# A change to a kernel

A Trainium2 kernel in raw Bass. Each change is traced through the code before it is run; then its result is given, and at the end why.

## The inputs

From the reference program:

~~~python
D_MODEL = 1024
BATCH = 1
SEQ = 256
DEPTH = 1
N_HEADS = 8
QK_NOPE_DIM = 64
QK_ROPE_DIM = 32
V_HEAD_DIM = 64
Q_LORA_RANK = 256
KV_LORA_RANK = 128
ATTN_WIDTH = N_HEADS * V_HEAD_DIM
CONV_WIDTH = 512
CONV_K = 3
N_BRANCH = 2
BRANCH_WIDTH = 512
D_FF = 2816
N_SUB = 3
ROPE_THETA = 10000.0
Q_BLOCK = 128
EPS = 1e-6
IN_COLS = Q_LORA_RANK + KV_LORA_RANK + QK_ROPE_DIM + 3 * CONV_WIDTH + N_BRANCH * D_MODEL
GRID_W = 64
HEAD_DIM_A = 128
N_Q_HEADS_A = 8
N_KV_HEADS_A = 2
HEAD_DIM_B = 64
N_HEADS_PER_DIL = 4
DIL_PAIRS = ((128, 1), (512, 4), (2048, 16))
N_HEADS_B = N_HEADS_PER_DIL * len(DIL_PAIRS)
BAND_BLOCK = 64
N_REL_BUCKETS = 32
REL_MAX_DIST = 1024
D_FF_2 = 4 * D_MODEL
D_PLE = 256
NORM_EPS = 1e-6
NEG_INF = -1e30
SPLIT_SIZES = (
    N_Q_HEADS_A * HEAD_DIM_A,
    N_KV_HEADS_A * HEAD_DIM_A,
    N_KV_HEADS_A * HEAD_DIM_A,
    N_HEADS_B * HEAD_DIM_B,
    N_HEADS_B * HEAD_DIM_B,
    N_HEADS_B * HEAD_DIM_B,
    D_MODEL,
    D_MODEL,
)
def setup_inputs(seed=0):
    out = dict(first_inputs(seed))
    for name, value in second_inputs(seed + 1).items():
        if name != "x":
            out[name + "_2"] = value
    return out
def setup_inputs(seed=0):
    import zlib
    import numpy as np
    out = dict(_drawn_inputs(seed))
    spreads = {}
    factors = {'b_ada': 2.871,
     'q_a_norm': 8.0,
     'kv_a_norm': 8.0,
     'q_norm_nope': 8.0,
     'k_norm_nope': 8.0,
     'q_norm_rope': 8.0,
     'k_norm_rope': 8.0,
     'norm_mix_g_2': 7.644,
     'b_gate_2': 21.684,
     'q_norm_g_2': 8.0,
     'k_norm_g_2': 8.0,
     'norm_ple_g_2': 200.0,
     'norm_mlp_g_2': 5.835,
     'p_2': 3.428,
     'w_ple_gate_2': 4.888,
     'w_ple_2': 3.437}
    for name, (base, spread) in spreads.items():
        noise = np.random.default_rng([zlib.crc32(name.encode()), seed]).standard_normal(out[name].shape)
        drawn = base * np.exp(spread * noise) if base else spread * noise
        out[name] = __import__('jax').numpy.asarray(drawn.astype(out[name].dtype))
    for name, factor in factors.items():
        out[name] = (out[name] * factor).astype(out[name].dtype)
    return out
~~~

## The kernel

This version passes the check below. Parts that the changes do not touch are left out, as marked.

~~~python
from contextlib import ExitStack
import concourse.bass as bass
from concourse import mybir
F32 = mybir.dt.float32
F32R = mybir.dt.float32r
I32 = mybir.dt.int32
ALU = mybir.AluOpType
ACT = mybir.ActivationFunctionType
AX = mybir.AxisListType
P = 128
S = 256
T = S // P
D = 1024
KD = D // P
N = 512
EPS = 1e-6
UNIT = 4 * N
SLOTS = 3
D_FF = 2816
FG = 256
GROUPS = D_FF // FG
D_FF_2 = 4096
GROUPS_2 = D_FF_2 // N
# ... lines 24 to 31 left out
HB, DB, NG = 4, 64, 3
A_SCALE = float(DA) ** -0.5
B_SCALE = float(DB) ** -0.5
ZB = NG * HB * DB
# ... lines 36 to 38 left out
RUN = 2 * P
# ... lines 40 to 43 left out
PAIRS = KD
ADA_FIRST = 2 * KD
# ... lines 46 to 51 stand in the diff
PIECES = (0, 3, 1, 2)
U_FFN = (0, 59)
# ... lines 54 to 56 left out
U_WOB, U_WOA, U_WO2, U_FF, U_PLE, U_PGATE = 114, 115, 119, 123, 153, 156
# ... lines 58 to 84 left out
def build(nc, A, out):
    ctx = ExitStack()
    with ctx:
        def sb(name, shape, dt=F32):
            return ctx.enter_context(nc.sbuf_tensor(name, shape, dt))
        signals = {}
        def sig(name):
            if name not in signals:
                signals[name] = ctx.enter_context(nc.semaphore(name))
            return signals[name]
        raw = sb("raw", [P, SLOTS, UNIT])
        whi = sb("whi", [P, SLOTS, UNIT], F32R)
        wlo = sb("wlo", [P, SLOTS, UNIT], F32R)
        ada = sb("ada", [P, 3, D])
        x = sb("x", [P, T, D])
        hT = sb("hT", [P, 2, KD, S], F32R)
# ... lines 101 to 132 left out
        silu = shaped(sp.take(T * N), "p (t n) -> p t n", t=T)
        hid = shaped(sp.take(T * N), "p (t n) -> p t n", t=T)
# ... lines 135 to 143 left out
        YP = ctx.enter_context(nc.psum_tensor("YP", [P, 4 * N], F32))
        GP = ctx.enter_context(nc.psum_tensor("GP", [P, 2 * N], F32))
        TP = ctx.enter_context(nc.psum_tensor("TP", [P, 2 * N], F32))
        def bank(ps, n):
            return ps[:, n * N:(n + 1) * N]
        def pair(ps, n=0):
            return ps[:, n * N:(n + 2) * N].rearrange("p (t n) -> p t n", t=2)
# ... lines 151 to 177 left out
        def group_out(i):
            return pair(TP) if isinstance(i, int) and i == 0 else pair(GP)
# ... lines 180 to 182 left out
        w_hi, w_lo, w_used = sig("unit_hi"), sig("unit_lo"), sig("unit_used")
# ... lines 184 to 195 left out
        hT_hi, hT_lo = hT[:, 0], hT[:, 1]
        def two(n0, k):
            hi = bT[:, n0:n0 + k * S].rearrange("p (k s) -> p k s", k=k)
            lo = bT[:, n0 + k * S:n0 + 2 * k * S].rearrange("p (k s) -> p k s", k=k)
            return hi, lo
        hidT = two(0, 4)
# ... lines 202 to 265 left out
        turn = shaped(sp.take(2 * T * 16), "p (u t r) -> p u t r", u=2, t=T)
# ... lines 267 to 367 left out
        def _(pe):
            def passes(out_ap, xT, k, t, slot, at, width, start, stop):
                return passes_of(out_ap, xT, k, t, whi[:, slot, at:at + width], wlo[:, slot, at:at + width], start, stop)
            def passes_of(out_ap, xT, k, t, hi, lo, start, stop):
                tok = slice(t * P, (t + 1) * P)
# ... lines 373 to 378 stand in the diff
                        pe.wait_ge(w_lo, u + k // 4 + 1)
                    if each is not None:
                        pe.wait_ge(sig(each[0]), each[1] + k + 1)
                    for t in range(T):
                        last = passes(outs[t][:, 0:width], xT, k, t, (u + k // 4) % SLOTS, (k % 4) * N, width,
# ... lines 384 to 386 left out
            def rows_unit(v, slot, xT, k0, nk, start, stop, js=(0, 1)):
                pe.wait_ge(w_lo, v + 1)
                for j in js:
                    for t in range(T):
                        for n in range(2):
                            last = passes(bank(YP, 2 * t + n), xT, k0 + j, t, slot, (2 * j + n) * N, N,
                                          start and j == 0, stop and j == 1)
                if 1 in js:
                    last.then_inc(w_used, 1)
# ... lines 396 to 420 left out
            def project_first(phase, u, outs, insert, width=N, ahead=False):
                for t in range(T):
                    if phase == 1:
                        pe.wait_ge(sig("bvec_set"), t + 1)
                    for k in range(KD):
# ... lines 426 to 445 left out
                        if t == T - 1 and k % 4 == 3:
                            last.then_inc(sig("first_up") if ahead and k == KD - 1 else w_used, 1)
# ... lines 448 to 461 left out
            def project_tiles(u, xT, nk, outs, phase=None, at=None):
                for t in range(T):
                    for k in range(nk):
                        if t == 0 and k % 4 == 0:
                            pe.wait_ge(w_lo, u + k // 4 + 1)
                        if t == T - 1 and k == at:
                            turn_tile(phase, 0)
                        last = passes(outs[t], xT, k, t, (u + k // 4) % SLOTS, k % 4 * N, N, k == 0, k == nk - 1)
# ... lines 470 to 477 left out
                last.then_inc(sig("bvec"), 1)
            def swiglu(f, u0):
# ... lines 480 to 511 stand in the diff
                    if k:
                        pe.wait_ge(sig("piece_lo"), FIRST - 1 + k)
                    pe.wait_ge(sig("h0"), k + 1)
                    for i, g in enumerate(PIECES if k == 0 else range(FIRST)):
                        if k == 0 and i < FIRST - 1:
                            pe.wait_ge(sig("piece_lo"), i + 1)
                        elif k == 0:
                            pe.wait_ge(w_lo, 1)
                        elif i == 2:
# ... lines 521 to 523 left out
                        if k == KD - 1 and g == FIRST - 1:
# ... lines 525 to 528 left out
                        if k == KD - 1 and g < FIRST - 1:
                            last.then_inc(sig("first_up"), 1)
                    last.then_inc(w_used, 1)
                def first_turns(i):
                    pe.wait_ge(hid_ready, i + 1)
# ... lines 534 to 538 left out
                def first_rows(i):
                    pe.wait_ge(hidT_ready, i + 1)
                    rows_unit(KD + i, (KD + i) % SLOTS, first_hidT(i), 0, 2, i == 0, False)
                if f == 0:
                    for k in range(KD):
                        first_up(k)
                    first_turns(1)
                    pe.wait_ge(hid_ready, 3)
                    first_rows(0)
                    first_turns(2)
                    first_rows(1)
# ... lines 550 to 568 stand in the diff
                return [bank(ps, 0), bank(ps, 1)]
            Y01, Y23, G01, T01 = ([bank(YP, 0), bank(YP, 1)], [bank(YP, 2), bank(YP, 3)],
                                  halves(GP), halves(TP))
            x_hl = (hT_hi, hT_lo)
            pe.wait_ge(sig("c_loaded"), 16)
            pe.wait_ge(sig("ones_set"), 1)
            for n in range(2):
                last = nc.tensor.matmul(bank(GP, n), ones[0:1, :], c_row[:, n * N:(n + 1) * N], start=True, stop=True)
# ... lines 577 to 653 left out
            def some_chunks(a, b, waits):
                for m in range(a, b):
# ... lines 656 to 662 left out
                    for t in range(T):
                        for at, name, value in waits:
# ... lines 665 to 780 left out
            def class_passes(out_ap, k, t, slot, at, width):
                x_hi, x_lo = [classes(v[:, k, :])[:, t, :] for v in x_hl]
                hi, lo = whi[:, slot, at:at + width], wlo[:, slot, at:at + width]
# ... lines 784 to 830 left out
            def turn_z(r):
# ... lines 832 to 837 left out
                src, at = (zq, 2 * r * P) if r < 4 else (zkv, 0) if r == 4 else (zb, 2 * (r - 5) * P)
# ... lines 839 to 893 left out
            def values_b(s):
# ... lines 895 to 900 left out
                for j, (g, k) in enumerate(((0, 0), (0, 1), (1, t), (2, t))):
                    at = 2 * ZB + (g * HB + h) * DB
# ... lines 903 to 974 left out
            for k in range(KD):
# ... lines 976 to 980 left out
                for t in range(T):
                    last = passes(bank(GP, t), mT2, k, t, (U_WO2 + k // 4) % SLOTS, k % 4 * N, N, k == 0, k == KD - 1)
                if k % 4 == 3:
                    last.then_inc(w_used, 1)
            project_tiles(U_WO2 + 2, mT2, KD, T01, 4, 4)
            hid_ready, hidT_ready, past = sig("hid"), sig("hidT"), 2 * GROUPS
# ... lines 987 to 1005 stand in the diff
            def ff_turn():
                pe.wait_ge(hid_ready, past + 2)
                for k in range(4):
                    for t in range(T):
                        last = nc.tensor.transpose(TP[:, k * S + t * P:k * S + (t + 1) * P],
                                                   hid[:, t, k * P:(k + 1) * P], ident[:, :])
                last.then_inc(sig("hid_turned"), 1)
            def ff_down(c, half, v, slot):
                pe.wait_ge(hidT_ready, c * 2 + (past + half + 1))
                rows_unit(v, slot, hidT, 2 * half, 2, isinstance(c, int) and (c, half) == (0, 0), False)
            project_first(4, U_FF, [bank(TP, 0), bank(TP, 1)], (0, 4))
            ff_up(1, 0, U_FF + 2, (U_FF + 2) % SLOTS, True)
            ff_down(0, 0, U_FF + 3, (U_FF + 3) % SLOTS)
            ff_down(0, 1, U_FF + 4, (U_FF + 4) % SLOTS)
            ff_up(1, 1, U_FF + 5, (U_FF + 5) % SLOTS)
            with pe.Fori(0, 2) as m:
                for r in range(3):
                    v = U_FF + 6 + 4 * r
                    for half in range(2):
                        ff_down(m * 3 + (1 + r), half, m * 12 + (v + half), (v + half) % SLOTS)
                    for half in range(2):
# ... lines 1027 to 1033 stand in the diff
                for k in range(2):
                    last = passes(bank(GP, t), pT, k, t, U_PLE % SLOTS, (2 * k + n) * N, N, k == 0, k == 1)
                if (t, n) == by_half[-1]:
# ... lines 1037 to 1039 left out
            ff_down(GROUPS_2 - 1, 0, U_PLE + 1, (U_PLE + 1) % SLOTS)
            pe.wait_ge(hidT_ready, past + 2 * GROUPS_2)
            pe.wait_ge(sig("ple_copied"), 4)
            last_rows([U_PLE + 2], hidT, 5, 2)
# ... lines 1044 to 1055 left out
        def _(act):
            def hi(q, slot):
# ... lines 1058 to 1061 left out
                nc.scalar.activation(whi[:, slot, :], raw[:, slot, :], ACT.Copy).then_inc(w_hi, 1)
# ... lines 1063 to 1093 left out
            def scaled_hi(name, ready, base, ps, dst, n, gain, first=0):
                for k in range(first, n):
                    act.wait_ge(sig(ready), base + k // 2 + 1)
# ... lines 1097 to 1107 left out
            def copy(dst, src, name):
                nc.scalar.activation(dst, src, ACT.Copy).then_inc(sig(name), 1)
            def bias_copy(g, ps):
                act.wait_ge(sig("bvec"), g + 1)
                n = min(SPAN, RUNS * RUN - g * SPAN)
                copy(bvec[0:HB, g * SPAN:g * SPAN + n], ps[0:HB, 0:n], "bvec_set")
# ... lines 1114 to 1118 left out
            def first_h(k):
# ... lines 1120 to 1122 left out
                                     scale=modA[:, k:k + 1]).then_inc(sig("hy_ready0"), 1)
                act.wait_ge(sig("hy_ready0"), k + 1)
# ... lines 1125 to 1143 stand in the diff
                    if i < FIRST - 1:
                        act.wait_ge(sig("first_up"), i + 1)
                    else:
                        act.wait_ge(w_used, KD)
                    if i >= 2:
                        act.wait_ge(sig("hid"), i - 1)
                    nc.scalar.activation(first_silu[i], first_banks[i][:, :, 0:FG], ACT.Silu).then_inc(sig("silu"), 1)
                def first_hi(i):
                    act.wait_ge(sig("hid_turned"), i + 1)
                    nc.scalar.activation(first_hidT(i)[0], first_turn(i).rearrange("p (k s) -> p k s", k=2),
                                         ACT.Copy).then_inc(sig("hidT_hi"), 1)
                if f == 0:
# ... lines 1156 to 1161 left out
                    first_silu_of(FIRST - 1)
# ... lines 1163 to 1168 left out
                    act.wait_ge(sig("angles"), 1)
                    nc.scalar.activation(ang[:, :, :, :], ang[:, :, :, :], ACT.Sin).then_inc(sig("sines"), 1)
# ... lines 1171 to 1186 stand in the diff
                with act.Fori(6, 8) as i:
                    group(i)
                spread_gate(2 * f)
                with act.Fori(8, GROUPS - 1) as i:
# ... lines 1191 to 1198 stand in the diff
                    hi(*c)
            act.dma_start(c_row, A["c"]).then_inc(sig("c_loaded"), 16)
# ... lines 1201 to 1203 left out
            nc.scalar.activation(nm[:, 0:1], ones[:, 0:1], ACT.Silu)
# ... lines 1205 to 1208 left out
            nc.scalar.activation(c_act[:, :], GP[:, :], ACT.Silu).then_inc(sig("c_act"), 1)
# ... lines 1210 to 1216 left out
            def first_hi_piece(i):
                c = slice(PIECES[i] * N, (PIECES[i] + 1) * N)
                nc.scalar.activation(whi[:, 0, c], raw[:, 0, c], ACT.Copy)\
                    .then_inc(sig("piece_hi") if i < FIRST - 1 else w_hi, 1)
# ... lines 1221 to 1302 left out
            for t in range(T):
# ... lines 1304 to 1309 left out
                nc.scalar.activation(Kn[:, t, :, 0:NOPE], bank(GP, t).rearrange("p (h d) -> p h d", h=H),
                                     ACT.Copy).then_inc(sig("k_in"), 1)
            nc.scalar.activation(Qn[:, :, :, NOPE:QK], TP[:, 0:2 * 256].rearrange("p (t h d) -> p t h d", t=T, h=H),
                                 ACT.Copy).then_inc(sig("q_in"), 1)
# ... lines 1314 to 1325 left out
            nc.scalar.activation(gates[:, :, 0:N], pair(YP, 2), ACT.Sigmoid).then_inc(sig("gate_set"), 1)
# ... lines 1327 to 1337 left out
            nc.scalar.activation(gates[:, :, N:2 * N], pair(GP), ACT.Sigmoid).then_inc(sig("gate_set"), 1)
# ... lines 1339 to 1408 left out
            nc.scalar.activation(ahead_hi, ahead_raw, ACT.Copy).then_inc(sig("v_in"), 1)
# ... lines 1410 to 1536 left out
            his(122, U_FF + 1)
            gained(4, 0, "mlp")
            his(U_FF + 1, U_FF + 2)
            gained(4, 1, "mlp")
            his(U_FF + 2, U_FF + 3)
# ... lines 1542 to 1544 left out
            square(4, 0, 1)
            def unit_at(v, m=0):
                hi(m * 4 + v // SLOTS, v % SLOTS)
# ... lines 1548 to 1554 stand in the diff
                     "hidT_hi")
# ... lines 1556 to 1564 stand in the diff
            square(4, 1, 1)
            ff_cross(1, 0, U_FF + 3)
            unit_at(U_FF + 5)
            act.wait_ge(w_used, U_FF + 4)
            ff_hi(1, 0)
            unit_at(U_FF + 6)
            unit_at(U_FF + 7)
            act.wait_ge(sig("last_loaded"), 32)
            copy(pT[0][:, :, :], pT32[:, :, :], "pT_hi")
            with act.Fori(0, 2) as m:
                for r in range(3):
                    v = U_FF + 6 + 4 * r
# ... lines 1577 to 1635 left out
        def _(dve):
# ... lines 1637 to 1646 left out
            def lo(q, slot):
# ... lines 1648 to 1715 left out
            def modulate(phase, sub):
                b0 = COLS["b_ada"][0] + 24 * sub
                link(nc.vector.tensor_tensor(mod[:, 24 * sub:24 * sub + 16], mod[:, 24 * sub:24 * sub + 16],
                                             cols[:, b0:b0 + 16], ALU.add))
                link(nc.vector.scalar_tensor_tensor(modA[:, :], mod[:, 24 * sub + 8:24 * sub + 16], 1.0,
                                                    col("norm_w", KD * sub, KD), ALU.add, ALU.mult))
                nc.vector.tensor_scalar(modA[:, :], modA[:, :], 1.0 / RS_SCALE, None, ALU.mult)\
                    .then_inc(sig("mod_ready"), 1)
            def split(phase, t, ks):
                for k in ks:
# ... lines 1726 to 1732 left out
                    else:
                        dve.wait_ge(sig(f"hy_ready{t}"), ready(phase, t, k))
                        link(nc.vector.tensor_copy(hT_hi[:, k, tok(t)], hy[:, k, tok(t)]))
                        nc.vector.tensor_tensor(hT_lo[:, k, tok(t)], hy[:, k, tok(t)], hT_hi[:, k, tok(t)].bitcast(F32),
                                                ALU.subtract).then_inc(sig(f"h{t}"), 1)
# ... lines 1738 to 1743 left out
            def scaled_lo(name, ready, base, ps, dst, n, gain, first=0):
                for k in range(first, n):
                    dve.wait_ge(sig(ready), base + k - k % 2 + 2)
# ... lines 1747 to 1824 left out
            def axial_tables():
                dve.wait_ge(sig("table_loaded"), 48)
                cosx, sinx = tabs_a[:, 0], tabs_a[:, 1]
                for w, name in ((1, "ka"), (0, "qa")):
# ... lines 1829 to 1833 left out
                            nc.vector.tensor_tensor(tabs_a[:, 2 * w + 1, t, a], g[:, o:o + 32], sinx[:, t, a], ALU.mult)
                        ins = nc.vector.tensor_tensor(tabs_a[:, 2 * w, t, :], g[:, :], cosx[:, t, :], ALU.mult)
# ... lines 1836 to 1850 stand in the diff
                    return [(i + (base + 2 + j) // SLOTS, (base + 2 + j) % SLOTS) for j in range(3)]
                per = RING4 if f == 0 else RING
                ada0 = ADA_FIRST + RING4 * (1 - FIRST) if f == 0 else ADA - 3 * RING
                def ada_of(i, j):
                    if f == 0:
                        ada_block(j, i - (FIRST - 1), mod4[:, j:j + 1])
                    else:
                        ada_block(j, i + (ada0 - ADA_RING3) // RING + (ADA_RING3 - ADA_FIRST) // RING4, mod4[:, j:j + 1])
                def ada_keep(i, skip=0):
                    dve.wait_ge(ada_done, i * per + (ada0 + per))
                    at = i * per + ada0
                    nc.vector.tensor_copy(mod[:, at + skip:at + per] if isinstance(i, int) else mod[:, bass.ds(at, per)],
                                          mod4[:, skip:per]).then_inc(sig("mod_kept"), 1)
# ... lines 1864 to 1878 stand in the diff
                        ada_keep(i)
                def first_hidden(i):
                    dve.wait_ge(sig("silu"), i + 1)
                    nc.vector.tensor_tensor(first_hid[i], first_silu[i], first_banks[i][:, :, FG:2 * FG], ALU.mult)\
                        .then_inc(sig("hid"), 1)
                def first_hidden_lo(i):
                    dve.wait_ge(sig("hidT_hi"), i + 1)
                    hi_, lo_ = first_hidT(i)
                    nc.vector.tensor_tensor(lo_, first_turn(i).rearrange("p (k s) -> p k s", k=2),
                                            hi_.bitcast(F32), ALU.subtract).then_inc(sig("hidT"), 1)
                if f == 0:
# ... lines 1890 to 1903 left out
                    for j in range(RING4):
                        ada_of(FIRST - 1, j)
                    ada_keep(FIRST - 1)
                    rope_tables()
                    with dve.Fori(FIRST, FIRST + 1) as i:
                        group(i, True)
                    gate_columns(0, 0.5)
                    with dve.Fori(FIRST + 1, GROUPS - 1) as i:
# ... lines 1912 to 1921 stand in the diff
                        group(i, True)
                    gate_columns(2, 0.5)
                    axial_tables()
                    with dve.Fori(3, GROUPS - 1) as i:
# ... lines 1926 to 1937 stand in the diff
            def ada_some(a, b):
                for n in range(a, b):
# ... lines 1940 to 1943 left out
            def gtbank(t, n):
                return bank((GP, TP)[n], t)
# ... lines 1946 to 1955 left out
            def first_lo_piece(i):
# ... lines 1957 to 1959 left out
                else:
                    dve.wait_ge(w_hi, 1)
                    dve.wait_ge(sig("piece_lo"), FIRST - 1)
                nc.vector.tensor_tensor(wlo[:, 0, c], raw[:, 0, c], whi[:, 0, c].bitcast(F32), ALU.subtract)\
                    .then_inc(sig("piece_lo") if i < FIRST - 1 else w_lo, 1)
# ... lines 1965 to 1969 left out
            def first_lo_half(k, half):
                slot, c = k % SLOTS, slice(half * 2 * N, (half + 1) * 2 * N)
                if half:
                    dve.wait_ge(w_hi, k + 1)
                    dve.wait_ge(sig("piece_lo"), FIRST - 1 + k)
                else:
                    dve.wait_ge(sig("piece_hi"), FIRST - 1 + k)
                nc.vector.tensor_tensor(wlo[:, slot, c], raw[:, slot, c], whi[:, slot, c].bitcast(F32), ALU.subtract)\
                    .then_inc(w_lo if half else sig("piece_lo"), 1)
            ada_pair(1)
            for k in range(1, KD):
                first_lo_half(k, 0)
                first_lo(k)
                first_lo_half(k, 1)
# ... lines 1984 to 1990 stand in the diff
                    dve.wait_ge(sig("piece_hi"), HEAD_PIECES + j + 1)
                else:
                    dve.wait_ge(w_hi, U_C0 + 2)
                nc.vector.tensor_tensor(wlo[:, slot, c], raw[:, slot, c], whi[:, slot, c].bitcast(F32), ALU.subtract)\
# ... lines 1995 to 2062 left out
            nc.vector.tensor_tensor(xv[:, :, :], xv[:, :, :], pair(GP), ALU.mult).then_inc(sig("u_set"), 1)
# ... lines 2064 to 2147 left out
            for h in range(H):
# ... lines 2149 to 2163 left out
                if h == 6:
                    los(54, 55)
                    dve.wait_ge(sig("oT_hi"), 1)
                    nc.vector.tensor_tensor(oT[1][:, 0:2, :], bank(TP, 0).rearrange("p (k s) -> p k s", k=2),
                                            oT[0][:, 0:2, :].bitcast(F32), ALU.subtract).then_inc(sig("oT"), 2)
# ... lines 2169 to 2194 left out
            nc.vector.tensor_tensor(ahead_lo, ahead_raw, ahead_hi.bitcast(F32), ALU.subtract).then_inc(sig("u_set"), 1)
# ... lines 2196 to 2373 left out
            los(121, U_FF + 1)
# ... lines 2375 to 2378 left out
            los(U_FF + 1, U_FF + 2)
            gained_lo(4, 1, "mlp", range(KD))
            los(U_FF + 2, U_FF + 3)
            norm_factor(4, 0)
# ... lines 2383 to 2392 stand in the diff
                dve.wait_ge(sig("hidT_hi"), c * 2 + (2 * GROUPS + half + 1))
                nc.vector.tensor_tensor(hidT[1][:, 2 * half:2 * half + 2, :],
                                        hid[:, half, :].rearrange("p (k s) -> p k s", k=2),
# ... lines 2396 to 2402 stand in the diff
                dve.wait_ge(sig("hidT_hi"), 2 * GROUPS + half + 1)
                nc.vector.tensor_tensor(hidT[1][:, 2 * half:2 * half + 2, :],
                                        bank(TP, half).rearrange("p (k s) -> p k s", k=2),
                                        hidT[0][:, 2 * half:2 * half + 2, :].bitcast(F32), ALU.subtract)\
                    .then_inc(sig("hidT"), 1)
            unit_at(U_FF + 4)
            ff_sum(1, 0)
# ... lines 2410 to 2412 left out
            unit_at(U_FF + 5)
            ff_lo(1, 0)
            unit_at(U_FF + 6)
# ... lines 2416 to 2473 left out
def constants():
# ... lines 2475 to 2498 left out
    for b, (g, phase) in enumerate(((0, -1), (0, 0), (0, 1), (1, 0), (2, 0))):
# ... lines 2500 to 2502 left out
        at = b * RUN + np.arange(RUN)
        onehot[BUCKETS, at[seen]] = 0.0
        onehot[bucket(dist)[seen], at[seen]] = 1.0
    return causal, inv, axial, onehot
def stream(w):
    import numpy as np
    out = np.zeros((UNITS + 1, P, UNIT), np.float32)
    def full(u):
        return u + (u >= AHEAD)
    def put(u, blocks):
        per = UNIT // blocks.shape[2]
        for j in range(0, blocks.shape[0], per):
            b = blocks[j:j + per]
            out[u + j // per, :, :b.shape[0] * b.shape[2]] = b.transpose(1, 0, 2).reshape(P, -1)
    def chunk(u, m):
# ... lines 2518 to 2523 stand in the diff
            c = slice(i * FG, (i + 1) * FG)
            u = full(U_FFN[f]) + (0 if i == 0 else 3 * i - 1)
# ... lines 2526 to 2533 stand in the diff
    chunk(full(U_C0), win[:, :C0])
    for u, a in ((full(U_XV), 0), (full(U_GC), 2), (full(U_GB), 1)):
        chunk(u, win[:, C0 + a * CH:C0 + (a + 1) * CH])
    for n in range(4):
        chunk(full(U_GATE) + 2 * n, win[:, C0 + 3 * CH + n * N:C0 + 3 * CH + (n + 1) * N])
    uq = w["w_uq"][0].reshape(2, P, H, QK)
    ukv = w["w_ukv"][0].reshape(P, H, 2 * NOPE)
    out[full(U_UQ)] = np.concatenate([uq[0, :, :, :NOPE].reshape(P, N), uq[1, :, :, :NOPE].reshape(P, N),
                                uq[0, :, :, NOPE:].reshape(P, 256), uq[1, :, :, NOPE:].reshape(P, 256),
                                ukv[:, :, :NOPE].reshape(P, N)], axis=1)
    out[full(U_UKV), :, :N] = ukv[:, :, NOPE:].reshape(P, N)
# ... lines 2545 to 2554 left out
    chunk(full(U_KVA), w2[:, nq:nq + 2 * nkv])
    for n in range(2):
        chunk(full(U_QA) + 2 * n, w2[:, n * N:(n + 1) * N])
    b0 = nq + 2 * nkv
    for n in range(4):
        chunk(full(U_ZB) + 2 * n, w2[:, b0 + n * N:b0 + (n + 1) * N])
        chunk(full(U_GATE2) + 2 * n, w2[:, b0 + 3 * ZB + n * N:b0 + 3 * ZB + (n + 1) * N])
    chunk(full(U_ZBH), w2[:, b0 + 4 * N:b0 + 3 * ZB])
    put(full(U_WOB), w["w_out_b_2"][0].reshape(2, P, D))
    put(full(U_PLE), w["w_ple_2"][0].reshape(2, P, D))
    for c in range(GROUPS_2):
        a = slice(c * N, (c + 1) * N)
        if c == 0:
# ... lines 2568 to 2575 stand in the diff
def kernel(**inputs):
    import numpy as np
# ... lines 2578 to 2581 left out
    def down(v):
        return v.reshape(-1, P).T
# ... lines 2584 to 2619 left out
~~~

## The check

Each version is built for the chip and then run in the instruction-level simulator with its race detector on. The run must end, and the outputs must be finite and agree with the reference within bounds. A version can fail by a data race, a semaphore race, a deadlock, NaN or inf, wrong values, a read of memory that it has not written, or a refusal by the build. The simulator fills memory that was never written with NaN and refuses most reads of bytes that still belong to an earlier tile.

## Change 1, to the kernel above

~~~diff
--- before.py
+++ after.py
@@ -46,6 +46,7 @@
 ADA_RING3 = 6 * KD
 RING4, RING = 4, 3
 FIRST = 4
+INNER = 2 * (2 * GROUPS - FIRST - 1)
 HEAD_PIECES = FIRST - 1 + KD
 WARM_X, WARM = 24, 16
 OUTER = 3
@@ -373,6 +374,18 @@
                 nc.tensor.matmul(out_ap, xT[0][:, k, tok], hi, start=start, stop=False)
                 nc.tensor.matmul(out_ap, xT[0][:, k, tok], lo, start=False, stop=False)
                 return nc.tensor.matmul(out_ap, xT[1][:, k, tok], hi, start=False, stop=stop)
+            def stationary(out_ap, slot, j):
+                both = out_ap.rearrange("p (a s) -> p a s", a=2)
+                for k in range(KD):
+                    at = (j * KD + k) * P
+                    hi, lo = whi[:, slot, at:at + P], wlo[:, slot, at:at + P]
+                    if k < KD - 1:
+                        nc.tensor.matmul(both, hi, hT[:, :, k, :], start=k == 0, stop=False)
+                        nc.tensor.matmul(out_ap[:, 0:S], lo, hT_hi[:, k, :], start=False, stop=False)
+                    else:
+                        nc.tensor.matmul(out_ap[:, 0:S], lo, hT_hi[:, k, :], start=False, stop=False)
+                        last = nc.tensor.matmul(both, hi, hT[:, :, k, :], start=False, stop=True)
+                return last
             def project(u, xT, nk, outs, width=N, each=None):
                 for k in range(nk):
                     if k % 4 == 0:
@@ -480,32 +493,29 @@
                 hid_ready, hidT_ready, turned_h = sig("hid"), sig("hidT"), sig("hid_turned")
                 past = GROUPS * f
                 base = u0 - f
-                def up(v, slot, half):
+                n0 = FIRST - (GROUPS - FIRST + FIRST - 1) * f
+                def up(i, v, slot, half):
                     pe.wait_ge(w_lo, v + 1)
-                    for j in range(4):
-                        k = 4 * half + j
-                        for t in range(T):
-                            last = passes(bank(GP, t), (hT_hi, hT_lo), k, t, slot, j * N, N, k == 0, k == KD - 1)
+                    if not isinstance(i, int) or i > n0:
+                        pe.wait_ge(sig("plus"), i * 2 + (half - 2 * n0 - 1))
+                    else:
+                        pe.wait_ge((hid_ready, hidT_ready)[half], FIRST)
+                    for j in range(2):
+                        last = stationary(bank((GP, TP)[half], j), slot, j)
                     last.then_inc(w_used, 1)
                 def turn(i):
                     pe.wait_ge(hid_ready, i + (past + 1))
                     for k in range(2):
                         for t in range(T):
-                            last = nc.tensor.transpose(TP[:, k * S + t * P:k * S + (t + 1) * P],
+                            last = nc.tensor.transpose(YP[:, k * S + t * P:k * S + (t + 1) * P],
                                                        hid[:, t, k * P:(k + 1) * P], ident[:, :])
                     last.then_inc(turned_h, 1)
-                def group(i, q_of, last=False):
+                def group(i, q_of):
                     (qa, sa), (qb, sb_), (qc, sc) = q_of
-                    up(qa * SLOTS + sa, sa, 0)
-                    up(qb * SLOTS + sb_, sb_, 1)
+                    up(i, qa * SLOTS + sa, sa, 0)
+                    up(i, qb * SLOTS + sb_, sb_, 1)
                     pe.wait_ge(hidT_ready, i + past)
-                    if last:
-                        rows_unit(qc * SLOTS + sc, sc, hidT, 0, 2, False, False, (0,))
-                        turn(i)
-                        rows_unit(qc * SLOTS + sc, sc, hidT, 0, 2, False, False, (1,))
-                    else:
-                        rows_unit(qc * SLOTS + sc, sc, hidT, 0, 2, False, False)
-                        turn(i)
+                    rows_unit(qc * SLOTS + sc, sc, hidT, 0, 2, False, False)
                 def places(i):
                     return [(i + (base - 1 + j) // SLOTS, (base - 1 + j) % SLOTS) for j in range(3)]
                 def first_up(k):
@@ -550,19 +560,19 @@
                     pe.wait_ge(hidT_ready, 3)
                     first_turns(3)
                     first_rows(2)
-                    with pe.Fori(FIRST, GROUPS - 1) as i:
+                    group(FIRST, places(FIRST))
+                    with pe.Fori(FIRST + 1, GROUPS - 1) as i:
                         group(i, places(i))
                 else:
                     project_first(2, u0, [bank(TP, 0), bank(TP, 1)], (0, 7), N, True)
-                    up(base + 2, (base + 2) % SLOTS, 0)
+                    up(1, base + 2, (base + 2) % SLOTS, 0)
                     turn(0)
-                    up(base + 3, (base + 3) % SLOTS, 1)
+                    up(1, base + 3, (base + 3) % SLOTS, 1)
                     pe.wait_ge(hidT_ready, past + 1)
                     rows_unit(base + 4, (base + 4) % SLOTS, hidT, 0, 2, True, False)
-                    turn(1)
                     with pe.Fori(2, GROUPS - 1) as i:
                         group(i, places(i))
-                group(GROUPS - 1, places(GROUPS - 1), True)
+                group(GROUPS - 1, places(GROUPS - 1))
                 pe.wait_ge(hidT_ready, past + GROUPS)
                 last_rows([base + 32], hidT, 3 if f else None, 2)
             def halves(ps):
@@ -987,19 +997,9 @@
             def ff_up(c, half, v, slot, turn=False):
                 pe.wait_ge(w_lo, v + 1)
                 if not isinstance(c, int) or c >= 2:
-                    pe.wait_ge(sig("ff_sum"), c * 2 + (half - 3))
+                    pe.wait_ge(sig("plus"), c * 2 + (half - 3 + INNER))
                 for j in range(2):
-                    out_ = bank((GP, TP)[half], j)
-                    both = out_.rearrange("p (a s) -> p a s", a=2)
-                    for k in range(KD):
-                        at = (j * KD + k) * P
-                        hi, lo = whi[:, slot, at:at + P], wlo[:, slot, at:at + P]
-                        if k < KD - 1:
-                            nc.tensor.matmul(both, hi, hT[:, :, k, :], start=k == 0, stop=False)
-                            nc.tensor.matmul(out_[:, 0:S], lo, hT_hi[:, k, :], start=False, stop=False)
-                        else:
-                            nc.tensor.matmul(out_[:, 0:S], lo, hT_hi[:, k, :], start=False, stop=False)
-                            last = nc.tensor.matmul(both, hi, hT[:, :, k, :], start=False, stop=True)
+                    last = stationary(bank((GP, TP)[half], j), slot, j)
                     if turn and j == 0:
                         ff_turn()
                 last.then_inc(w_used, 1)
@@ -1027,7 +1027,7 @@
                         ff_up(m * 3 + (2 + r), half, m * 12 + (v + 2 + half), (v + 2 + half) % SLOTS)
             pe.wait_ge(sig("pT"), 1)
             pe.wait_ge(w_lo, U_PLE + 1)
-            pe.wait_ge(sig("ff_sum"), 2 * GROUPS_2 - 3)
+            pe.wait_ge(sig("plus"), 2 * GROUPS_2 - 3 + INNER)
             for t, n in by_half:
                 if n:
                     pe.wait_ge(sig("ple_copied"), t + 1)
@@ -1125,19 +1125,20 @@
                 nc.scalar.activation(hT_hi[:, k, :], hy0[:, k, :], ACT.Copy).then_inc(sig("h_hi0"), 1)
             def swiglu(f, u0):
                 base = u0 - f
-                def silu_of(i, v):
-                    if isinstance(i, int) and i == 0:
-                        act.wait_ge(sig("first_up"), FIRST)
-                    else:
-                        act.wait_ge(w_used, v + 1)
-                    if not isinstance(i, int) or i >= 1:
-                        act.wait_ge(sig("hid"), i + GROUPS * f)
-                    nc.scalar.activation(silu[:, :, 0:FG], group_out(i)[:, :, 0:FG], ACT.Silu)\
-                        .then_inc(sig("silu"), 1)
+                n0 = FIRST - (GROUPS - FIRST + FIRST - 1) * f
+                def cross(i, half):
+                    act.wait_ge(w_used, i * 3 + (base + half))
+                    act.wait_ge(sig("hid"), i + GROUPS * f)
+                    copy(silu[:, half, :].rearrange("p (j s) -> p j s", j=2), pair((GP, TP)[half])[:, :, S:2 * S],
+                         "cross")
+                def silu_of(i):
+                    act.wait_ge(sig("plus"), i * 2 + (1 - 2 * n0))
+                    nc.scalar.activation(silu[:, 0, :], silu[:, 0, :], ACT.Silu).then_inc(sig("silu"), 1)
                 def hidden_hi(i, k0=0):
-                    act.wait_ge(sig("hid_turned"), i + (GROUPS * f + 1))
-                    nc.scalar.activation(hidT[0][:, k0:k0 + 2, :], TP[:, 0:2 * S].rearrange("p (k s) -> p k s", k=2),
-                                         ACT.Copy).then_inc(sig("hidT_hi"), 1)
+                    act.wait_ge(sig("hid"), i + (GROUPS * f + 1))
+                    if k0 == 0:
+                        act.wait_ge(w_used, i * 3 + (base + 2))
+                    copy(hidT[0][:, k0:k0 + 2, :], hid[:, 0, :].rearrange("p (k s) -> p k s", k=2), "hidT_hi")
                 def places(i):
                     return [(i + (base + 2 + j) // SLOTS, (base + 2 + j) % SLOTS) for j in range(3)]
                 def first_silu_of(i):
@@ -1171,16 +1172,20 @@
                     his(13, 14)
                 else:
                     his(base + 3, base + 4)
-                    silu_of(0, base + 1)
+                    act.wait_ge(sig("first_up"), FIRST)
+                    nc.scalar.activation(silu[:, :, 0:FG], pair(TP)[:, :, 0:FG], ACT.Silu).then_inc(sig("silu"), 1)
                     his(base + 4, base + 5)
-                    hidden_hi(0)
+                    act.wait_ge(sig("hid_turned"), FIRST + 1)
+                    copy(hidT[0][:, 0:2, :], bank(YP, 0).rearrange("p (k s) -> p k s", k=2), "hidT_hi")
                 def group(i):
                     a, b, c = places(i)
+                    cross(i, 0)
                     hi(*a)
-                    silu_of(i, i * 3 + base)
+                    silu_of(i)
+                    cross(i, 1)
                     hi(*b)
+                    hidden_hi(i)
                     hi(*c)
-                    hidden_hi(i)
                 with act.Fori(1 if f else FIRST, 6) as i:
                     group(i)
                 store_gate(2 * f)
@@ -1191,8 +1196,10 @@
                     group(i)
                 i = GROUPS - 1
                 a, b, c = places(i)
+                cross(i, 0)
                 hi(*a)
-                silu_of(i, i * 3 + base)
+                silu_of(i)
+                cross(i, 1)
                 hi(*b)
                 hidden_hi(i, 2)
                 if f:
@@ -1548,7 +1555,7 @@
             def ff_cross(c, half, used):
                 act.wait_ge(w_used, used)
                 copy(silu[:, half, :].rearrange("p (j s) -> p j s", j=2),
-                     pair((GP, TP)[half])[:, :, S:2 * S], "relu")
+                     pair((GP, TP)[half])[:, :, S:2 * S], "cross")
             def ff_hi(c, half):
                 act.wait_ge(sig("hid"), c * 2 + (2 * GROUPS + half + 1))
                 copy(hidT[0][:, 2 * half:2 * half + 2, :], hid[:, half, :].rearrange("p (k s) -> p k s", k=2),
@@ -1556,9 +1563,9 @@
             unit_at(U_FF + 3)
             act.wait_ge(w_used, U_FF + 2)
             for t in range(T):
-                nc.scalar.activation(silu[:, t, :], bank(TP, t), ACT.Relu).then_inc(sig("relu"), 1)
+                nc.scalar.activation(silu[:, t, :], bank(TP, t), ACT.Relu).then_inc(sig("cross"), 1)
             unit_at(U_FF + 4)
-            act.wait_ge(sig("hid_turned"), 2 * GROUPS + 1)
+            act.wait_ge(sig("hid_turned"), FIRST + 2)
             for half in range(2):
                 copy(hidT[0][:, 2 * half:2 * half + 2, :], bank(TP, half).rearrange("p (k s) -> p k s", k=2), "hidT_hi")
             square(4, 1, 0)
@@ -1836,15 +1843,19 @@
                     link(ins)
             def swiglu(f, u0):
                 base = u0 - f
+                n0 = FIRST - (GROUPS - FIRST + FIRST - 1) * f
+                def plus(i, half):
+                    dve.wait_ge(sig("cross"), i * 2 + (half + 1 - 2 * n0))
+                    a = silu[:, half, :].rearrange("p (j s) -> p j s", j=2)
+                    nc.vector.tensor_tensor(a, pair((GP, TP)[half])[:, :, 0:S], a, ALU.add).then_inc(sig("plus"), 1)
                 def hidden(i):
                     dve.wait_ge(sig("silu"), i + (GROUPS * f + 1))
-                    if not isinstance(i, int) or i >= 1:
-                        dve.wait_ge(sig("hid_turned"), i + GROUPS * f)
-                    nc.vector.tensor_tensor(hid[:, :, 0:FG], silu[:, :, 0:FG], group_out(i)[:, :, FG:2 * FG], ALU.mult)\
+                    dve.wait_ge(sig("plus"), i * 2 + (2 - 2 * n0))
+                    nc.vector.tensor_tensor(hid[:, 0, :], silu[:, 0, :], silu[:, 1, :], ALU.mult)\
                         .then_inc(sig("hid"), 1)
                 def hidden_lo(i, k0=0):
                     dve.wait_ge(sig("hidT_hi"), i + (GROUPS * f + 1))
-                    nc.vector.tensor_tensor(hidT[1][:, k0:k0 + 2, :], TP[:, 0:2 * S].rearrange("p (k s) -> p k s", k=2),
+                    nc.vector.tensor_tensor(hidT[1][:, k0:k0 + 2, :], hid[:, 0, :].rearrange("p (k s) -> p k s", k=2),
                                             hidT[0][:, k0:k0 + 2, :].bitcast(F32), ALU.subtract)\
                         .then_inc(sig("hidT"), 1)
                 def places(i):
@@ -1864,15 +1875,17 @@
                     dve.wait_ge(sig("mod_kept"), i + (GROUPS - FIRST) * f + (1 if f else 2 - FIRST))
                 def group(i, with_ada):
                     a, b, c = places(i)
+                    plus(i, 0)
                     lo(*a)
                     if with_ada:
                         ada_of(i, 0)
+                    plus(i, 1)
                     hidden(i)
                     lo(*b)
                     if with_ada:
                         ada_of(i, 1)
+                    hidden_lo(i)
                     lo(*c)
-                    hidden_lo(i)
                     if with_ada:
                         for j in range(2, per):
                             ada_of(i, j)
@@ -1912,10 +1925,14 @@
                         group(i, True)
                 else:
                     los(base + 3, base + 4)
-                    hidden(0)
+                    dve.wait_ge(sig("silu"), GROUPS + 1)
+                    nc.vector.tensor_tensor(hid[:, :, 0:FG], silu[:, :, 0:FG], pair(TP)[:, :, FG:2 * FG], ALU.mult)\
+                        .then_inc(sig("hid"), 1)
                     los(base + 4, base + 5)
                     ada_of(0, 1)
-                    hidden_lo(0)
+                    dve.wait_ge(sig("hidT_hi"), GROUPS + 1)
+                    nc.vector.tensor_tensor(hidT[1][:, 0:2, :], bank(YP, 0).rearrange("p (k s) -> p k s", k=2),
+                                            hidT[0][:, 0:2, :].bitcast(F32), ALU.subtract).then_inc(sig("hidT"), 1)
                     ada_of(0, 2)
                     ada_keep(0, 1)
                     with dve.Fori(1, 3) as i:
@@ -1926,12 +1943,15 @@
                         group(i, False)
                 i = GROUPS - 1
                 a, b, c = places(i)
+                plus(i, 0)
                 lo(*a)
                 if f == 0:
                     ada_last(0, 2)
+                    modulate(1, 1)
+                plus(i, 1)
                 hidden(i)
+                hidden_lo(i, 2)
                 lo(*b)
-                hidden_lo(i, 2)
             def ada_last(a, b):
                 for j in range(a, b):
                     ada_block(j, GROUPS - FIRST, mod[:, ADA_RING3 - RING4 + j:ADA_RING3 - RING4 + j + 1])
@@ -1984,7 +2004,6 @@
                 if k + 1 < KD:
                     ada_pair(k + 1)
             swiglu(0, U_FFN[0])
-            modulate(1, 1)
             def c0_lo(j):
                 slot, c = (U_C0 + 1) % SLOTS, slice(j * N, j * N + C0)
                 if j < 3:
@@ -2383,10 +2402,10 @@
             def unit_at(v, m=0):
                 lo(m * 4 + v // SLOTS, v % SLOTS)
             def ff_sum(c, half):
-                dve.wait_ge(sig("relu"), c * 2 + (half + 1))
+                dve.wait_ge(sig("cross"), c * 2 + (half + 1 + INNER))
                 a = silu[:, half, :].rearrange("p (j s) -> p j s", j=2)
-                nc.vector.tensor_tensor(a, pair((GP, TP)[half])[:, :, 0:S], a, ALU.add).then_inc(sig("ff_sum"), 1)
-                dve.wait_ge(sig("ff_sum"), c * 2 + (half - 1))
+                nc.vector.tensor_tensor(a, pair((GP, TP)[half])[:, :, 0:S], a, ALU.add).then_inc(sig("plus"), 1)
+                dve.wait_ge(sig("plus"), c * 2 + (half - 1 + INNER))
                 nc.vector.scalar_tensor_tensor(hid[:, half, :], silu[:, half, :], 0.0, silu[:, half, :],
                                                ALU.max, ALU.mult).then_inc(sig("hid"), 1)
             def ff_lo(c, half):
@@ -2396,7 +2415,7 @@
                                         hidT[0][:, 2 * half:2 * half + 2, :].bitcast(F32), ALU.subtract)\
                     .then_inc(sig("hidT"), 1)
             for t in range(T):
-                dve.wait_ge(sig("relu"), t + 1)
+                dve.wait_ge(sig("cross"), t + 1 + INNER)
                 nc.vector.tensor_tensor(hid[:, t, :], silu[:, t, :], silu[:, t, :], ALU.mult).then_inc(sig("hid"), 1)
             unit_at(U_FF + 3)
             for half in range(2):
@@ -2518,6 +2537,8 @@
         if m.shape[1] < N and m.shape[1] != 256:
             m = np.concatenate([m, np.zeros((m.shape[0], N - m.shape[1]), m.dtype)], axis=1)
         put(u, m.reshape(-1, P, m.shape[1]))
+    def rows_of(m):
+        return m.reshape(KD, P, 2, P).transpose(1, 2, 0, 3).reshape(P, UNIT)
     for f in range(2):
         w13, w2 = w["ffn_w13"][0, f], w["ffn_w2"][0, f]
         for i in range(GROUPS):
@@ -2526,8 +2547,11 @@
             both = np.concatenate([w13[:, :D_FF][:, c], w13[:, D_FF:][:, c]], axis=1)
             if f == 0 and i < FIRST:
                 out[0:KD, :, i * N:(i + 1) * N] = both.reshape(KD, P, N)
+            elif i == 0:
+                chunk(u, both)
             else:
-                chunk(u, both)
+                for half in range(2):
+                    out[u + half] = rows_of(both[:, half * FG:(half + 1) * FG])
             at = KD + i if f == 0 and i < FIRST - 1 else 3 * i + 4 if i < GROUPS - 1 else 32
             put(full(U_FFN[f]) + at, w2[c].reshape(2, P, D))
     win = w["w_in"][0]
@@ -2568,8 +2592,7 @@
             chunk(full(U_FF), w["w_ff1_2"][0][:, a])
         else:
             for half, u in enumerate((2, 5) if c == 1 else (4 * c, 4 * c + 1)):
-                blocks = w["w_ff1_2"][0][:, a].reshape(KD, P, 4, P)[:, :, 2 * half:2 * half + 2]
-                out[full(U_FF) + u] = blocks.transpose(1, 2, 0, 3).reshape(P, UNIT)
+                out[full(U_FF) + u] = rows_of(w["w_ff1_2"][0][:, a][:, half * FG:(half + 1) * FG])
         at = 3 if c == 0 else 4 * c + 2 if c < GROUPS_2 - 1 else 31
         put(full(U_FF) + at, w["w_ff2_2"][0][a].reshape(4, P, D))
     return np.delete(out, AHEAD, 0), out[AHEAD]
~~~

### Trace

1. Hunks in diff order.
   - INNER = 2·(22−4−1) = 34.
   - PE gains `stationary`.
   - `up` writes transposed results: gate in GP, up half in TP. It waits `plus`, `hid` or `hidT`.
   - `turn` targets YP bank 0 and leaves `group`.
   - FIRST is peeled from the Fori. In f=1, `up(1,…)` surrounds `turn(0)`.
   - `ff_up` uses `stationary` and `plus`+INNER.
   - ACT gains `cross`, an in-place `silu_of`, and `hidden_hi` reading `hid`. `relu` becomes `cross`.
   - The `hid_turned` base becomes FIRST+2.
   - DVE gains `plus`; `hidden` and `hidden_lo` use `hid[:,0]`. `modulate(1,1)` moves earlier, and `ff_sum` becomes `plus`.
   - Host: `rows_of` packs the up units.

2. Does `plus` count right? n0 is 4 for f=0 and −6 for f=1. `plus(i,half)` is increment 2(i−n0)+half+1: 1 and 2 at i=4; 13 and 14 at i=10; 15 and 16 at f=1, i=1; 33 and 34 at i=10. The total is 34 = INNER. `cross` numbers alike, one ACT increment per half, and DVE waits `i*2 + (half + 1 - 2 * n0)`, the same number. `silu_of` waits 2i+1−2n0, which is `plus(i,0)`. The counts agree.

3. Is GP or TP overwritten early? `up(i,half)` waits 2i+half−2n0−1. At i=5 this is 1 or 2, i.e. `plus(4,half)`; at i=10 it is 11 or 12, `plus(9,half)`. `plus` itself waits for `cross`, so both reads of the pair are finished. At i=4, GP waits `hid`≥4 and TP waits `hidT`≥4. Those cover all of `first_hidden` and `first_hidden_lo`. The banks of `first_turn` are left out, but `first_turns(3)` precedes the group. In f=1, `up(1,0)` has a threshold of 13, already met, and GP was the target of this same unit before. `up(1,1)` rewrites TP, where group 0 was projected. `turn(0)` stands ahead and waits `hid`≥12, after the multiply that reads TP and after the silu that multiply waited for. Closed.

4. Does `w_used` match units? f=0, base 0: eight first units and three rows units give 11. Group 4 uses units 11, 12, 13, giving 12, 13, 14. `cross(4,0)` waits 12, `cross(4,1)` 13, `hidden_hi(4)` 14. f=1, base 58: with `ahead`, the second chunk increments `first_up`, so `project_first` leaves 60. `up(1,0)` with unit 60 gives 61 and `up(1,1)` gives 62, matching 3+58+half; rows unit 62 gives 63, matching `hidden_hi(1)`. At i=10, f=0 the waits are 30 and 31, after units 29 and 30. Exact.

5. Can the three queues wait in a circle? For group i ACT does cross0, hi(a), silu, cross1, hi(b), hidden_hi, hi(c). DVE does plus0, lo(a), plus1, hidden, lo(b), hidden_lo, lo(c). PE rows(i) needs only `hidT` of i−1 and a unit prepared in the previous trip, so `hidden_hi(i)` waiting for rows(i) is satisfiable. Each DVE wait on ACT names an item placed before anything ACT needs from it. `up(i+1,0)` waits on `plus(i,0)`, which is earlier. In the last group a is unit 32, the one `last_rows([base + 32])` takes, and `hidden_hi(10,2)` needs no rows wait because rows(10) reads chunks 0–1. No cycle.

6. Are `silu`, `hid` and `hidT` overwritten while read? `cross(i,0)` and `cross(i,1)` wait `hid`≥i+11f, so `hidden(i-1)` has read both silu halves. `hidden(i)` waits `silu`(i), issued on ACT's strict FIFO after `hidden_hi(i-1)`; DVE moreover waited for `hidT_hi` of i−1 in `hidden_lo(i-1)`. The `hidden_lo(i)` write to `hidT[1]` inherits the rows wait through `hidT_hi`. At f=1, i=1, `hidden` overwrites `hid` which `turn(0)` reads: its `plus(1,1)` follows `cross(1,1)`, which waits `w_used` 62, produced after `turn(0)`. The Trainium skill's page on TensorE says matmuls complete in program order, so that transpose is over.

7. Is YP bank 0 free for `turn(0)`? It waits for `hid` 12, behind both token tiles of the phase 2 projection; the exact drain lines are left out. Its readers, the ACT copy and DVE subtract, finish before `hidT`≥12, which guards `rows_unit(..., True, False)`. The start there overwrites the bank, as intended.

8. Do the accumulation flags hold? In `stationary`, k=0 starts with the full 512-column product; later ones add, and `lo` adds only to columns 0:256. The Trainium skill's PSUM page says the starting matmul clears the bits of the whole bank and quadrants; each bank has one group open, with j=0 finishing before j=1 in another bank. `both` is [128,2,256], 512 fp32, one bank. Columns S:2S hold hi·hT_lo, which `cross` copies and `plus` adds. Each DVE add has one PSUM input.

9. Is the layout right? `rows_of` yields [p, j, k, c], flattened to (j·8+k)·128+c, equal to `at`. Half 0 is gate columns and half 1 up columns. `hid[:,0]` is silu(gate)·up as (j s), just what hidT wants as (k s). Group 0 of f=1 keeps `chunk` and the token layout, with matching printed silu, multiply and turn. `out[u + half]` uses the same two units as `chunk` did.

10. Do the other counters follow? `hid_turned`: 4 first turns, then 5 (ACT waits FIRST+1), then `ff_turn` 6 (waits FIRST+2). `hid`, `hidT` and `silu` remain 11 per f. FF: `cross` 35, 36, then `ff_cross(1,0)` 37 = 2+1+34; `ff_sum(1,0)` makes `plus` 35 and waits 35. `ff_up(2,0)` waits 35. The PLE wait is 47, `ff_sum(7,0)`, freeing GP.

11. Does the earlier `modulate(1,1)` read unready columns? It takes mod[24:40]. `ada_keep` with ada0=4 fills 36–39 at i=8 and 40–43 at i=9, all before the last group; `ada_last(0,2)` writes 44 and 45. The `mod_kept` formula gives 7 at i=9, which is that trip's keep. The input columns are ordered.

12. What remains is scratch aliasing: silu columns 256:512 are now used in all groups, and the lines defining the aliases are left out. Nothing printed puts live data there; `silu` is its own `take(T * N)`. The riskiest new access is `hidden(1)` in f=1 over `hid`, closed by the `w_used` 62 chain. The forecast is a pass.

Verdict before the run: it passes the check (chance of passing: 83 in 100).

### Result

The version passed the check. It also gave the right result on a Trainium2 chip.

## Why change 1 passed

A near version failed with a data race:

~~~text
PsumBankConflict: PSUM bank conflict (core 0): Activation READ(TP) and the earlier PE WRITE(TP) both use PSUM bank 7, partitions 0-31, and nothing orders them: the earlier instruction is PE instruction #1811 and engine Activation is only synchronized with PE instructions through #1805.
Prior Instruction I-1981 :  PE Matmult out=[dt.float32@TP_set+512:[[1024, 128], [1, 512]]] in=[dt.float32r@bT_set+512:[[4096, 128], [1, 512]], dt.float32r@hT_set+3456:[[4096, 128], [1, 128]]] start_tensor_calc=False stop_tensor_calc=False tile_size=(128, 128) tile_position=(0, 0) 
[cut]
~~~

From that version to this one:

~~~diff
--- before.py
+++ after.py
@@ -1173,5 +1173,5 @@
                 else:
                     his(base + 3, base + 4)
-                    act.wait_ge(w_used, base + 2)
+                    act.wait_ge(sig("first_up"), FIRST)
                     nc.scalar.activation(silu[:, :, 0:FG], pair(TP)[:, :, 0:FG], ACT.Silu).then_inc(sig("silu"), 1)
                     his(base + 4, base + 5)
~~~

The tight place is group 0 of the second FFN, where ACT reads both TP banks right after `project_first(2, u0, [bank(TP, 0), bank(TP, 1)], (0, 7), N, True)`. With `ahead`, the k=3 matmul of the last tile increments `w_used`, but the k=7 matmul increments `first_up`. The printed line is `last.then_inc(sig("first_up") if ahead and k == KD - 1 else w_used, 1)`. The first FFN gives `first_up` three increments (g < FIRST−1), so this is the fourth. `act.wait_ge(sig("first_up"), FIRST)` therefore waits for the last write to TP.

The near version waits `w_used` ≥ base + 2 = 60, which the k=3 increment already meets. Its message fits exactly. The PE write is to `TP_set+512`, token tile 1. The stationary operand at `hT_set+3456` is 2048 + 5·256 + 128: the low half, k=5, tile 1. The moving operand at `bT_set+512` is the second block of the weights held ahead. Three passes for each of k=4 and k=5 put that write six instructions after #1805, at #1811.

The rule comes from the message and the skill's PSUM page: two engines must be ordered when they touch one bank and quadrant. The chip run of this version passed; the near version on a chip is not run, but the page says such a collision raises an error and corrupts reads.

The trace in hindsight. Step 4 holds the deciding fact, that "the second chunk increments `first_up`", but no step follows it to ACT's first read of TP. Step 9 only calls that silu "matching printed".

Step 12 is false in "silu columns 256:512 are now used in all groups". In the swiglus, full rows are used by groups 4 to 10 of f=0 and 1 to 10 of f=1, 17 groups. Group 0 of f=1 still uses `silu[:, :, 0:FG]`, and f=0 groups 0 to 3 use `first_silu`.

Steps 3 (`first_turn` banks), 4 (start value of `w_used`), 7 (YP drain) and 12 (aliases) rested on left-out lines. The pass settles these for the simulator; the recounted semaphore values agree.

To carry over. When a projection's last chunk signals a different semaphore from its other chunks, check that the first reader of its PSUM banks on another engine waits, itself or through another engine that waited, on that last signal at its running count or on a later matmul's or drain's increment, not only on a count of the ring's unit counter that an earlier chunk's increment already meets.
